# A change to a kernel

A Trainium2 kernel in raw Bass. Each change is traced through the code before it is run; then its result is given, and at the end why.

## The inputs

From the reference program:

~~~python
D_MODEL = 1024
BATCH = 1
SEQ = 256
DEPTH = 2
N_EVEN = (DEPTH + 1) // 2
N_ODD = DEPTH // 2
RMS_EPS = 1e-6
SSM_GROUP = 16
SSM_GROUPS = D_MODEL // SSM_GROUP
SSM_STATE = 64
SSM_CHUNK = 128
DT_MIN = 1e-3
DT_MAX = 1e-1
MLA_HEADS = 16
MLA_NOPE = 64
MLA_ROPE = 32
MLA_V = 64
MLA_QK = MLA_NOPE + MLA_ROPE
MLA_Q_RANK = 384
MLA_KV_RANK = 256
ROPE_THETA = 10000.0
Q_BLOCK = 128
FFN_DIM = 2816
N_EXPERTS = 8
TOP_K = 2
EXPERT_DIM = 1792
kernel_name = 'hybrid_s5_mla_moe_sandwich_adaln'
~~~

The reference program's inputs, by name, type and shape:

~~~text
x: float32 [1, 256, 1024]
c: float32 [1, 1024]
positions: int32 [1, 256]
norm_g: float32 [2, 4, 1024]
w_ada: float32 [2, 1024, 6144]
b_ada: float32 [2, 6144]
ssm_a_re: float32 [1, 64, 64]
ssm_a_im: float32 [1, 64, 64]
ssm_log_dt: float32 [1, 64]
ssm_b_re: float32 [1, 64, 64, 16]
ssm_b_im: float32 [1, 64, 64, 16]
ssm_c_re: float32 [1, 64, 16, 64]
ssm_c_im: float32 [1, 64, 16, 64]
ssm_d: float32 [1, 1024]
ssm_w_glu: float32 [1, 1024, 2048]
ffn_w_in: float32 [1, 1024, 5632]
ffn_w_out: float32 [1, 2816, 1024]
mla_w_in: float32 [1, 1024, 672]
mla_q_norm: float32 [1, 384]
mla_kv_norm: float32 [1, 256]
mla_w_uq: float32 [1, 384, 1536]
mla_w_ukv: float32 [1, 256, 2048]
mla_w_o: float32 [1, 1024, 1024]
moe_w_router: float32 [1, 1024, 8]
moe_b_router: float32 [1, 8]
moe_w_in: float32 [1, 8, 1024, 3584]
moe_w_out: float32 [1, 8, 1792, 1024]
~~~

## The kernel

This version passes the check below. Parts that the changes do not touch are left out, as marked.

~~~python
import math
from contextlib import ExitStack
import numpy as np
import concourse.bass as bass
from concourse import mybir
F32, F32R, I32, U32 = mybir.dt.float32, mybir.dt.float32r, mybir.dt.int32, mybir.dt.uint32
ALU, ACT, AX = mybir.AluOpType, mybir.ActivationFunctionType, mybir.AxisListType
P = 128
D = 1024
DT = D // P
SEQ = 256
TT = SEQ // P
# ... lines 13 to 18 left out
FSTEPS, MSTEPS = FFN // FB, ED // FB
H, NOPE, ROPE, VD = 16, 64, 32, 64
QK = NOPE + ROPE
QR, KR = 384, 256
PROJ = QR + KR + ROPE
# ... lines 24 to 57 left out
V_FFN = 8
V_MLA = V_FFN + 3 * FSTEPS
V_MOE = V_MLA + 12
V_ALL = V_MOE + 3 * MSTEPS * NE
RAW_OF_ADA = {n: r for r, (k, n) in enumerate(STREAM) if k == "ada"}
RAW_OF_W = {n: r for r, (k, n) in enumerate(STREAM) if k == "w"}
def loads_of(kind, n):
    if kind == "ada" or V_MLA <= n < V_MOE:
# ... lines 66 to 68 left out
    m, steps = (n - V_FFN, FSTEPS) if n < V_MLA else (n - V_MOE, MSTEPS * NE)
    return 1 if m == 3 * steps - 1 or (m >= 2 and (m + 1) % 3 == 2) else 2
RAW_COUNT, _slots = [], [0] * RING
for _r, (_k, _n) in enumerate(STREAM):
    _slots[_r % RING] += 16 * loads_of(_k, _n)
    RAW_COUNT.append(_slots[_r % RING])
def program(nc, x_in, c_in, pos_in, norm_g, w_ada, b_ada, a_re, a_im, log_dt, b_re, b_im, c_re, c_im, d_in,
# ... lines 76 to 78 left out
    with ctx:
# ... lines 80 to 93 left out
        S = at("s5_state", [P, 2, GI, NJ], 104)
# ... lines 95 to 128 left out
        PSQ = at("proj_squares", [P, 4, 512], 176)
# ... lines 130 to 140 left out
        PR = at("mla_proj", [P, TT, PROJ], 152)
        CQH = at("cq_hi", [P, 5, SEQ], 160, F32R)
        CQL = at("cq_lo", [P, 5, SEQ], 165, F32R)
# ... lines 144 to 151 left out
        C32 = at("cq_f32", [P, 5, SEQ], 176)
# ... lines 153 to 172 left out
        VY = at("v_y", [P, D], 164)
        VT = at("v_prod_t", [P, 2, 2, P], 168)
        VC = at("v_cols", [P, 2, TT], 170)
        VH = at("v_one_hot", [P, 2, TT, P], 176)
        kc = 204
        IDENT = at("ident", [P, P], kc)
        VEC = at("vec_t", [P, 88], kc + .5)
        MOD = at("mod_t", [P, NSEC, DT], kc + .875)
        CS = at("rope_cs", [P, 2, TT, HALF], kc + 1.25)
        ST = at("stats", [P, 32], kc + 1.5)
        CB = at("c_bcast", [P, DT, 32], kc + 1.625)
        MASK = at("mask", [P, SEQ], kc + 1.625)
        PT = at("one_hot_t", [P, SEQ], kc + 1.625)
        PTR = at("one_hot_tr", [P, SEQ], kc + 1.625, F32R)
        IOTA = at("iota", [P, P], kc + 2.625)
        IOTI = nc.alloc_sbuf_tensor_at("iota_i", [P, P], I32, offset=BASE + int(142 * KB))
        PS = ctx.enter_context(nc.psum_tensor("ps", [P, 8, 512], F32))
        LG = at("logits", [P, TT, NE], 200)
        M8 = at("top8", [P, TT, 8], 200.125)
        I8 = nc.alloc_sbuf_tensor_at("top8_idx", [P, TT, 8], U32, offset=BASE + int(200.25 * KB))
        IF = at("top_idx_f", [P, TT, 2], 200.375)
        WT = at("top_w", [P, 4, TT], 200.5)
        SEL = at("sel", [P, 2, TT, NE], 200.625)
        COMB = at("comb", [P, TT, NE], 200.875)
        MSK = at("chosen", [P, TT, NE], 201)
        SLOT = at("slot_of", [P, TT, NE], kc + 3.125)
        COMBP = at("comb_keep", [P, TT, NE], kc + 3.125 + 0.0625)
        POSI = nc.alloc_sbuf_tensor_at("pos_i", [P, TT], I32, offset=BASE + int((kc + 3.125 + 0.125) * KB))
        POSF = at("pos_f", [P, TT], kc + 3.125 + .15625)
        EPSC = at("eps_c", [P, 1], kc + 3.125 + .1875)
        WSL = at("slot_w", [P, 1], kc + 3.125 + .28125)
        CNT = nc.alloc_sbuf_tensor_at("expert_counts", [P, 16], I32, offset=BASE + int((kc + 3.125 + .3125) * KB))
        INVF = at("inv_freq", [P, HALF], kc + 3.125 + .21875)
        scr_gate = scratch("scr_gate", [4, D])
        scr_x = scratch("scr_x", [SEQ, D])
        raw_in = [sem(f"raw_in{i}") for i in range(RING)]
        row_in = [sem(f"row_in{i}") for i in range(2)]
        bias_in = [sem(f"bias_in{i}") for i in range(2)]
        gate_out = [sem(f"gate_out{i}") for i in range(4)]
        def sems(text):
            return [sem(n) for n in text.split()]
        ada_used, hi_done, lo_done, unit_used = sems("ada_used hi_done lo_done unit_used")
        at_ok, ident_ok, iota_ok, rows_in, a_in, bn_in, cn_in, x_ld, pos_ld = sems(
            "at_ok ident_ok iota_ok rows_in a_in bn_in cn_in x_ld pos_ld")
        vec_ps, vec_ok, ldt_ok, at_ps, ct_ps, ct_ok, cact_ok, cb_ok = sems(
            "vec_ps vec_ok ldt_ok at_ps ct_ps ct_ok cact_ok cb_ok")
        wide_ok, mrow_ok, mod_ps, mod_ok, gate_in, mask_ok = sems("wide_ok mrow_ok mod_ps mod_ok gate_in mask_ok")
        dch, ach, pch = sems("dve_chain act_chain pool_chain")
        dt_ok, tre_ok, ang_ok, fun_ok, bb_ok, shift_ok = sems("dt_ok tre_ok ang_ok fun_ok bb_ok shift_ok")
        rblk_ok, rt_ps, rt_ok, o_ok, strip_ps, strip_ok, m_zero, tab_ok = sems(
            "rblk_ok rt_ps rt_ok o_ok strip_ps strip_ok m_zero tab_ok")
        m_in = [sem(f"m_in{i}") for i in range(2)]
        n_ss, n_rt, n_tok, n_ps, n_f32, n_fa, n_hi, n_lo = sems("n_ss n_rt n_tok n_ps n_f32 n_fa n_hi n_lo")
        u_ps, u_ok, v_ps, s_ok, y_ps, yr_ok, yt_ok, zh_ok, zl_ok = sems(
            "u_ps u_ok v_ps s_ok y_ps yr_ok yt_ok zh_ok zl_ok")
# ... lines 228 to 235 stand in the diff
            "qk_ps qk_sb s_mm s_max e_ok pn_ok pt_ps pt_sb o_mm o_hi o_lo")
        rc_in, tri_ok, lg_ps, td_ok, te_ok, msk_ok, pos_ps, hot_ok, ovf_ok = sems(
            "rc_in tri_ok lg_ps td_ok te_ok msk_ok pos_ps hot_ok ovf_ok")
        g_mm, g_f32, g_hi, g_lo, e_silu, e_prod, t_ps, t_hi, t_lo, pt1_ps, pt1_sb, yh_ok, ysb_ok, sc_mm, acc_ok = sems(
            "g_mm g_f32 g_hi g_lo e_silu e_prod t_ps t_hi t_lo pt1_ps pt1_sb yh_ok ysb_ok sc_mm acc_ok")
        v_in = [sem(f"v_in{i}") for i in range(2)]
        v_used, v_hot, v_gps, v_x, v_gu, v_silu, v_prod, v_tps, v_t, v_y, v_sc, v_acc = sems(
            "v_used v_hot v_gps v_x v_gu v_silu v_prod v_tps v_t v_y v_sc v_acc")
        out_done = sem("out_done")
        def most_crowded(eng):
            eng.wait_ge(ovf_ok, 1)
            return eng.value_load(CNT[0:1, NE:NE + 1], min_val=0, max_val=SEQ)
        def second_passes(eng, most, body):
            passes = eng.alloc_register("passes")
            eng.reg_mov(passes, 0)
            with eng.If(most > P):
                with eng.Fori(0, NE) as e:
                    count = eng.value_load(CNT[0:1, bass.ds(e, 1)], min_val=0, max_val=SEQ)
                    with eng.If(count > P):
                        body(e, eng.snap(passes, min_val=0, max_val=3))
                        eng.reg_add(passes, passes, 1)
        def link(eng, s, box, ins):
            box[0] += 1
            ins.then_inc(s, 1)
            eng.wait_ge(s, box[0])
        block = ctx.enter_context(nc.Block())
        def wait_raw(eng, r):
            eng.wait_ge(raw_in[r % RING], RAW_COUNT[r])
        def step_piece(kind, s, w_in2, w_out2):
            if kind == "C":
                return "p (k n) -> p k n", dict(k=2), w_out2[s * FB:(s + 1) * FB, :].rearrange("(k p) n -> p k n", p=P)
            half = "AB".index(kind)
            src = w_in2.rearrange("(k p) (g n) -> p k g n", p=P, g=2)
            return ("p (k g n) -> p k g n", dict(k=4, g=2),
                    src[:, 4 * half:4 * half + 4, :, s * FB:(s + 1) * FB])
        def stream_step(m, steps):
            if m < 2:
                return 0, "AB"[m]
            if m == 3 * steps - 1:
                return steps - 1, "C"
            t, q = divmod(m + 1, 3)
            return (t, "AB"[q]) if q < 2 else (t - 1, "C")
        def unit_source(v):
            if v < V_FFN:
                return step_piece("AB"[v % 2], v // 2, w_glu, None)
            if v < V_MLA:
                t, kind = stream_step(v - V_FFN, FSTEPS)
                return step_piece(kind, t, ffn_in, ffn_out)
            if v < V_MOE:
                m = v - V_MLA
                if m < 3:
                    return "p (k n) -> p k n", dict(n=PROJ), \
                        mla_in.rearrange("(k p) n -> p k n", p=P)[:, 3 * m:min(3 * m + 3, DT), :]
                if m < 6:
                    return "p n -> p n", {}, w_uq[(m - 3) * P:(m - 2) * P, :]
# ... lines 291 to 297 left out
        def unit_width(v):
            m = v - V_MLA
            return (3, 3, 2)[m] * PROJ if 0 <= m < 3 else H * QK if 3 <= m < 6 else UNIT
# ... lines 301 to 327 left out
        def _(sp):
# ... lines 329 to 344 left out
            for r, (kind, n) in enumerate(STREAM[:RAW_OF_W[V_MOE + looped]]):
# ... lines 346 to 396 left out
        def _(pool):
            chain = [0]
            def link_(ins):
                link(pool, pch, chain, ins)
# ... lines 401 to 403 left out
            for g2 in range(2):
                for c, b in enumerate((b_re, b_im)):
# ... lines 406 to 418 left out
            pool.memset(EPSC[:, :], EPS).then_inc(iota_ok, 1)
# ... lines 420 to 466 left out
        def _(pe):
# ... lines 468 to 523 left out
            def keep_warm(n, bank):
                for i in range(n):
                    mm(PS[:, bank, 0:P], IDENT[:, :], IDENT[:, :], start=True, stop=True)
# ... lines 527 to 658 left out
            keep_warm(6, 7)
            for n in range(4):
                if n >= 2:
                    pe.wait_ge(glu_ok, TT * (n - 1))
                for half in range(2):
# ... lines 664 to 666 left out
                    for tt in range(TT):
# ... lines 668 to 673 left out
                        if tt == 1:
                            last.then_inc(unit_used, 1)
                        elif half == 1:
                            last.then_inc(glu_mm, 1)
            keep_warm(10, 7)
# ... lines 679 to 681 left out
            def ffn_down(t):
                v = V_FFN + (3 * t + 4 if t < FSTEPS - 1 else 3 * t + 2)
                wait_unit(v)
                w = unit(v, "p (k n) -> p k n", k=2)
                for ft in range(2):
                    f = 2 * t + ft
                    pe.wait_ge(f_lo, f + 1)
                    for tt in range(TT):
                        for dh in range(2):
                            last = mm3(PS[:, 2 * tt + dh, :], [x[:, f % 4, tt * P:(tt + 1) * P] for x in (GTH, GTL)],
                                       [x[:, ft, dh * 512:(dh + 1) * 512] for x in w], f == 0, f == 2 * FSTEPS - 1)
                        if f == 2 * FSTEPS - 1 and tt == 0:
                            last.then_inc(h_ps, 1)
                last.then_inc(unit_used, 1)
            pe.wait_ge(glu_ok, 8)
            for t in range(FSTEPS):
                va = V_FFN + 3 * t - (1 if t else 0)
                wait_unit(va)
                wait_unit(va + 1)
                wa, wb = [unit(v, "p (k g n) -> p k g n", k=4, g=2) for v in (va, va + 1)]
                for ft in range(2):
                    f = 2 * t + ft
                    if f >= 2:
                        pe.wait_ge(f_prod, f - 1)
                    for g in range(2):
                        for kt in range(DT):
                            w = wa if kt < 4 else wb
                            if f == 0 and g == 0:
                                pe.wait_ge(n_lo, kt + 1)
                            last = mm3(PS[:, 4 + f % 2, g * SEQ:(g + 1) * SEQ],
                                       [x[:, kt % 4, g, ft * P:(ft + 1) * P] for x in w],
                                       [x[:, kt, :] for x in (AH, AL)], kt == 0, kt == DT - 1)
                    last.then_inc(*((unit_used, 2) if ft else (f_mm, 1)))
                    if ft == 0 and t and t % 2 == 0 and 5 + t // 2 not in GATES:
                        mod_columns(5 + t // 2)
                if t:
                    ffn_down(t - 1)
                for n in range(26 + 2 * t, 26 + 2 * t + (ADA_PER_STEP(t) if t else 0)):
                    ada(n)
            ffn_down(FSTEPS - 1)
            for n in range(44, 48):
                ada(n)
            pe.wait_ge(wide_ok, NSEC)
            keep_warm(10, 7)
            norm_scaled(2, 4)
            pe.wait_ge(res_ok, 2 * TT)
            cols = ((0, QR), (QR, PROJ))
            for m in range(3):
                v = V_MLA + m
                wait_unit(v)
                w = unit(v, "p (k n) -> p k n", n=PROJ)
                for tt in range(TT):
                    for i, (c0, c1) in enumerate(cols):
                        for kt in range(3 * m, min(3 * m + 3, DT)):
                            if tt == 0 and i == 0:
# ... lines 737 to 761 stand in the diff
                for tt in range(TT):
                    if k == 0 and tt:
                        pe.wait_ge(q_sb, 6)
                    for b in range(4):
                        if k == 0 and tt == 0 and b == 2:
                            pe.wait_ge(q_sb, 2)
                        last = mm3(PS[:, (6 + 4 * tt + b) % 8, :], [x[:, 3 + k, tt * P:(tt + 1) * P] for x in (CQH, CQL)],
                                   [x[:, b * 512:(b + 1) * 512] for x in w], k == 0, k == 1)
                last.then_inc(unit_used, 1)
            pe.wait_ge(k_rope, 2 * TT)
            pe.wait_ge(q_rope, TT)
            def head_transpose(h):
                if h < 2:
                    pe.wait_ge(kv0_ok, 3 + 2 * h)
                    pe.wait_ge(kv1_ok, 1)
                if h == 2:
                    pe.wait_ge(kv0_ok, 8)
                    pe.wait_ge(kv1_ok, 8)
                if h >= 2:
                    pe.wait_ge(qk_sb, h - 1)
                for i, src in enumerate((Q, KF)):
                    for tt in range(TT):
                        last = tr(PS[0:QK, h % 2, (2 * i + tt) * P:(2 * i + tt + 1) * P], src[:, tt, h, :], IDENT[:, :])
                last.then_inc(qk_ps, 1)
            def head_scores(h):
                b = h % 2
                pe.wait_ge(qk_sb, h + 1)
                if h < 2:
                    pe.wait_ge(kv1_ok, 2 + 2 * h)
                if h >= 2:
                    pe.wait_ge(s_max, h - 1)
                mm(PS[:, 2 + b, 0:P], QKT[:, b, 0, 0:P], QKT[:, b, 1, 0:P], start=True, stop=True)
                mm(PS[:, 2 + b, P:3 * P], QKT[:, b, 0, P:], QKT[:, b, 1, :], start=True, stop=True).then_inc(s_mm, 1)
            def head_probs(h):
                b = h % 2
                pe.wait_ge(pn_ok, h + 1)
                if h >= 2:
                    pe.wait_ge(pt_sb, h - 1)
                for i in range(3):
                    last = tr(PS[:, 4 + b, i * P:(i + 1) * P], PB[:, h % 3, i * P:(i + 1) * P], IDENT[:, :])
                last.then_inc(pt_ps, 1)
            def head_values(h):
                b, pair = h % 2, h // 2
                pe.wait_ge(pt_sb, h + 1)
                if b == 0 and pair >= 2:
                    pe.wait_ge(o_lo, pair - 1)
                dst = PS[b * VD:(b + 1) * VD, 6 + pair % 2, 0:SEQ]
                mm(dst, VV[:, 0, h, :], PTB[:, b, 0:SEQ], start=True, stop=False)
                mm(dst[:, P:], VV[:, 1, h, :], PTB[:, b, SEQ:], start=False, stop=True).then_inc(o_mm, 1)
            for i in range(H + 4):
                if i < H:
                    head_transpose(i)
                if 0 <= i - 1 < H:
                    head_scores(i - 1)
                if 0 <= i - 4 < H:
# ... lines 817 to 820 left out
            for m in range(4):
                v = V_MLA + 8 + m
# ... lines 823 to 832 left out
                last.then_inc(unit_used, 1)
            keep_warm(20, 7)
# ... lines 835 to 841 left out
            keep_warm(8, 7)
# ... lines 843 to 896 left out
            def expert_down(i, tau, first, last_pair):
# ... lines 898 to 909 left out
                last.then_inc(unit_used, 1)
            def expert_pair(i, first, last_pair):
                for tau in range(2 * MSTEPS):
# ... lines 913 to 918 left out
                    for half, m in enumerate((a, b)):
# ... lines 920 to 927 left out
                        last.then_inc(unit_used, 1)
# ... lines 929 to 981 left out
        def _(act):
            chain = [0]
            def link_(ins):
                link(act, ach, chain, ins)
            af, cp = nc.scalar.activation, ACT.Copy
            done = [0]
            def split_to(v_end):
                while done[0] < v_end:
                    v = done[0]
                    slot, w = v % RING, unit_width(v)
                    wait_raw(act, RAW_OF_W[v])
                    if v >= RING:
                        act.wait_ge(unit_used, v - RING + 1)
                    af(HI[:, slot, 0:w], RAW[:, RAW_OF_W[v] % RING, 0:w], cp).then_inc(hi_done, 1)
                    done[0] += 1
            act.dma_start(LDT[64:96, :], log_dt.rearrange("(x g) -> g x", x=2),
                          allow_slow_non_contiguous=True).then_inc(a_in, 16)
            for i, a in enumerate((a_re, a_im)):
                act.dma_start(AROWS[32 * i:32 * i + 32, :, :], a.rearrange("(x g) p -> g x p", x=2)).then_inc(a_in, 16)
            for c, cc in enumerate((c_re, c_im)):
# ... lines 1002 to 1011 left out
            af(ST[:, 24:32], VEC[:, 72:80], ACT.Silu).then_inc(cact_ok, 1)
# ... lines 1013 to 1016 left out
            def norm_stats(m, src, junk):
                for tt in range(TT):
                    if m:
                        act.wait_ge(res_ok, (m - 1) * TT + tt + 1)
                    af(junk[:, tt, :], src[:, tt, :], ACT.Square, accum_out=ST[:, tt:tt + 1])\
                        .then_inc(n_ss, 1)
                    act.wait_ge(n_ss, TT * m + tt + 1)
                    af(ST[:, 6 + tt:7 + tt], ST[:, tt:tt + 1], ACT.Sqrt, bias=EPSC[:, :], scale=1.0 / D).then_inc(n_rt, 1)
            def zero_map(k):
                af(M[:, 16 * k:16 * k + 16, :], IDENT[:, :].unsqueeze(1).broadcast_to([P, 16, P]), cp, scale=0.0).then_inc(m_zero, 1)
# ... lines 1027 to 1032 left out
            def wide(s):
# ... lines 1034 to 1036 left out
                af(WIDE[:, s % 2, :], PS[:, (4 if s < 6 else 6) + s % 2, 0:256], cp).then_inc(wide_ok, 1)
# ... lines 1038 to 1041 left out
            def rt_copy(n):
                act.wait_ge(rt_ps, n + 1)
                af(RTC[n % 2][:, 4 * (n // 2):4 * (n // 2) + 4, :].rearrange("p g s -> p (g s)"), PS[:, 6 + n % 2, :], cp)\
                    .then_inc(rt_ok, 1)
            def norm_hi(m):
# ... lines 1047 to 1053 left out
                for dt in range(2):
                    act.wait_ge(n_f32, DT * m + dt + 1)
                    af(AH[:, dt, :], H32[:, dt, :], cp).then_inc(n_hi, 1)
                for n in range(2):
# ... lines 1058 to 1060 left out
                    if n:
                        act.wait_ge(n_f32, DT * m + DT)
                        af(AH[:, 4:6, :], H32[:, 4:6, :], cp).then_inc(n_hi, 2)
                    act.wait_ge(n_fa, 2 * m - 1 + n)
                    af(AH[:, 4 * n + 2:4 * n + 4, :], H32[:, 4 * n + 2:4 * n + 4, :], cp).then_inc(n_hi, 2)
            def strip_copies(part):
# ... lines 1067 to 1069 left out
                for g2 in range(2):
                    af(STRIPS[part][:, g2, :, :].rearrange("p a n -> p (a n)"), PS[:, 6 + g2, :], cp).then_inc(strip_ok, 1)
            def gelus(n):
# ... lines 1073 to 1075 left out
                af(AH[:, dt:dt + 2, :], H32[:, dt:dt + 2, :], cp).then_inc(zh_ok, 1)
            for n in range(16):
                rt_copy(n)
                if n == 1:
                    for c in range(2):
                        act.wait_ge(ct_ps, c + 1)
                        af(CT[:, c, :, :].rearrange("p g h -> p (g h)"), PS[:, c, :], cp).then_inc(ct_ok, 1)
# ... lines 1083 to 1090 left out
                if n == 11:
# ... lines 1092 to 1097 left out
                    for r in range(4):
                        af(U[:, :, :].rearrange("p (d g) j -> p g d j", g=8)[:, 2 * r:2 * r + 2, :, :],
                           PS[:, r, :].rearrange("p (a d j) -> p a d j", a=2, d=DT), cp).then_inc(u_ok, 1)
# ... lines 1101 to 1104 left out
            wide(4)
            strip_copies(1)
            m_blocks(act, 1, range(1, L, 2))
            wide(5)
            act.wait_ge(v_ps, 2)
            split_to(1)
            af(ST[:, 20:21], EPSC[:, :], ACT.Gelu_apprx_tanh)
            for n in range(4):
                gelus(n)
            split_to(2)
            act.dma_start(X[:, :, :], x_in[0].rearrange("(t p) n -> p t n", p=P)).then_inc(x_ld, 16)
            split_to(6)
            for n in range(4):
                for tt in range(TT):
                    act.wait_ge(*((glu_mm, n + 1) if tt == 0 else (unit_used, 2 * n + 2)))
                    if n >= 2:
                        act.wait_ge(glu_ok, TT * (n - 1))
                    af(SG[:, n % 2, tt, :], PS[:, 2 * (n % 2) + tt, FB:], ACT.Sigmoid).then_inc(sig_ok, 1)
                split_to(min(8 + 2 * n, V_FFN + 4))
            split_to(V_FFN + 4)
            def sqrt_ahead(n):
                af(ST[:, 20 + n:21 + n], EPSC[:, :], ACT.Sqrt)
            def residual_stats(n, rows, junk, ready):
                for tt in range(TT):
                    act.wait_ge(*ready[tt])
                    af(junk[tt], rows[tt], ACT.Square, accum_out=ST[:, 10 + tt:11 + tt]).then_inc(r_ss, 1)
                    act.wait_ge(r_ss, TT * n + tt + 1)
                    af(ST[:, 16 + tt:17 + tt], ST[:, 10 + tt:11 + tt], ACT.Sqrt, bias=EPSC[:, :], scale=1.0 / D).then_inc(r_rt, 1)
            banked = [PS[:, 2 * tt:2 * tt + 2, :].rearrange("p a n -> p (a n)") for tt in range(TT)]
            tok = [TOK[:, tt, :] for tt in range(TT)]
            sqrt_ahead(1)
            residual_stats(0, [TOK[:, tt, :] for tt in range(TT)], [SQ[:, :], SQ[:, :]], [(glu_ok, 7), (glu_ok, 8)])
            norm_stats(1, X, TOK)
            norm_hi(1)
            act.wait_ge(n_lo, DT)
            for t in range(FSTEPS):
                va = V_FFN + 3 * t - (1 if t else 0)
                for ft in range(2):
                    f = 2 * t + ft
                    split_to(va + 4 + ft if t else V_FFN + 3 + ft)
                    act.wait_ge(*((unit_used, va + 2) if ft else (f_mm, t + 1)))
                    if f >= 4:
                        act.wait_ge(f_prod, f - 3)
                    af(FS[:, f % 4, :], PS[:, 4 + f % 2, 0:SEQ], ACT.Silu).then_inc(f_silu, 1)
                    if ft == 0 and t:
                        split_to(va + 5)
                    act.wait_ge(f_prod, f + 1)
                    if f >= 4:
                        act.wait_ge(unit_used, V_FFN + 3 * (t - 2) + 5)
                    af(GTH[:, f % 4, :], FP[:, f % 4, :], cp).then_inc(f_hi, 1)
                split_to(va + 6 if t else V_FFN + 5)
                if t % 2 == 0 and t < FSTEPS - 1:
                    wide(6 + t // 2)
            sqrt_ahead(2)
            residual_stats(1, banked, tok, [(h_ps, 1), (unit_used, V_MLA)])
            wide(NSEC - 1)
# ... lines 1161 to 1179 stand in the diff
                act.wait_ge(p_f32, i + 1)
                af(CQH[:, i, :], C32[:, i, :], cp).then_inc(p_hi, 1)
            split_to(V_MLA + 11)
            act.wait_ge(unit_used, V_MLA + 6)
            act.wait_ge(x_out, 16)
            for tt in range(TT):
                if tt == 1:
                    act.wait_ge(k_rope, 2 * TT)
                for b in range(3):
                    af(Q[:, tt, :, :].rearrange("p h d -> p (h d)")[:, b * 512:(b + 1) * 512], PS[:, 3 * tt + b, :], cp)\
                        .then_inc(q_sb, 1)
            split_to(V_MLA + 12)
            af(ST[:, 23:24], EPSC[:, :], ACT.Exp)
            act.wait_ge(unit_used, V_MLA + 8)
            def kv_copy(b, value):
                kv = PS[:, (6 + b) % 8, :].rearrange("p (h d) -> p h d", h=4)
                if value:
                    af(VV[:, 0, 4 * b:4 * b + 4, :], kv[:, :, NOPE:], cp).then_inc(kv0_ok, 1)
                else:
                    af(KF[:, 0, 4 * b:4 * b + 4, 0:NOPE], kv[:, :, 0:NOPE], cp).then_inc(kv0_ok, 1)
            for b, value in ((0, 0), (2, 0), (2, 1), (3, 0), (3, 1)):
                kv_copy(b, value)
            for i in range(H + 5):
                if i == 1:
                    for b, value in ((1, 0), (0, 1), (1, 1)):
                        kv_copy(b, value)
                if i < H:
                    act.wait_ge(qk_ps, i + 1)
                    if i >= 2:
                        act.wait_ge(s_mm, i - 1)
                    af(QKT[:, i % 2, :, :].rearrange("p a s -> p (a s)"), PS[0:QK, i % 2, :], cp).then_inc(qk_sb, 1)
                h = i - 2
                if 0 <= h < H:
                    b = h % 3
                    act.wait_ge(s_max, h + 1)
                    for tt in range(TT):
                        pr = PB[:, b, 0:P] if tt == 0 else PB[:, b, P:]
                        last = af(pr, pr, ACT.Exp, bias=ST[:, 2 * b + tt:2 * b + tt + 1], scale=SCALE,
                                  accum_out=ST[:, 6 + 2 * b + tt:7 + 2 * b + tt])
                    last.then_inc(e_ok, 1)
                h = i - 5
                if h >= 0 and h % 2:
                    act.wait_ge(o_mm, h + 1)
                    af(OTH[:, h // 2, :], PS[:, 6 + (h // 2) % 2, 0:SEQ], cp).then_inc(o_hi, 1)
            act.dma_start(X[:, :, :], scr_x.rearrange("(t p) n -> p t n", p=P)).then_inc(x_ld, 16)
            split_to(V_MOE + 2)
            sqrt_ahead(3)
            residual_stats(2, banked, tok, [(h_ps, 2), (unit_used, V_MOE)])
            norm_stats(3, X, TOK)
            split_to(V_MOE + 4)
            af(ST[:, 23:24], EPSC[:, :], ACT.Exp)
            act.wait_ge(td_ok, 1)
            af(WT[:, 1, :], WT[:, 0, :], ACT.Exp).then_inc(te_ok, 1)
            def gather_columns(e, b, r, first=False, bank=7):
                act.wait_ge(g_mm, e * 2 + r + 1)
# ... lines 1235 to 1241 left out
                af(XEH[:, b, 4 * r:4 * r + 4, :].rearrange("p a s -> p (a s)"),
                   XE32[:, 4 * r:4 * r + 4, :].rearrange("p a s -> p (a s)"), cp).then_inc(g_hi, 1)
            def weighted_rows(e, b, first, last_expert):
                act.wait_ge(unit_used, e * (3 * MSTEPS) + (V_MOE + 3 * MSTEPS + (0 if last_expert else 2)))
# ... lines 1246 to 1249 left out
                af(YH[:, :], PS[:, 2 * b:2 * b + 2, :].rearrange("p a n -> p (a n)"), cp,
                   scale=WSL[:, 0:1]).then_inc(yh_ok, 1)
            def slot_rows(e, first):
# ... lines 1253 to 1255 left out
                af(PTR[:, :], PS[:, 7, 0:SEQ], cp)
                af(WSL[:, 0:1], PS[:, 7, SEQ:SEQ + 1], cp).then_inc(pt1_sb, 1)
            def split_moe(i, m):
# ... lines 1259 to 1261 left out
                act.wait_ge(unit_used, moe_at(i, m) - RING + 1)
                af(HI[:, (V_MOE + m) % RING, :], RAW[:, (RAW_OF_W[V_MOE] + m) % RING, :], cp).then_inc(hi_done, 1)
            def products_hi(i, tau, first):
                t = i * (2 * MSTEPS) + tau
                act.wait_ge(t_ps, t + 1)
                if not (first and tau < 2):
                    act.wait_ge(unit_used, moe_at(i, moe_units(first, False, tau - 2)[2]) + 1)
                af(EGH[:, tau % 2, :, :].rearrange("p a s -> p (a s)"), PS[:, 6, 0:2 * P], cp).then_inc(t_hi, 1)
            def expert_pair(i, first, last_pair):
                for tau in range(2 * MSTEPS):
# ... lines 1272 to 1285 left out
                    act.wait_ge(unit_used, moe_at(i, moe_units(first, last_pair, tau)[1]) + 1)
# ... lines 1287 to 1293 left out
            split_to(V_MOE + EARLY - 1)
            gather_columns(0, 0, 0, first=True)
            split_to(V_MOE + EARLY)
# ... lines 1297 to 1302 left out
            def second_pass(e, k):
# ... lines 1304 to 1307 left out
                af(VY[:, :], PS[:, 0:2, :].rearrange("p a n -> p (a n)"), cp).then_inc(v_y, 1)
# ... lines 1309 to 1316 left out
            act.wait_ge(x_out, 16)
# ... lines 1318 to 1320 left out
        def _(dve):
            chain = [0]
            v_ = nc.vector
            def link_(ins):
                link(dve, dch, chain, ins)
            tt_, ts_, stt = v_.tensor_tensor, v_.tensor_scalar, v_.scalar_tensor_tensor
            done = [0]
            def split_to(v_end):
                while done[0] < v_end:
                    v = done[0]
                    slot, w = v % RING, unit_width(v)
                    dve.wait_ge(hi_done, v + 1)
                    tt_(LO[:, slot, 0:w], RAW[:, RAW_OF_W[v] % RING, 0:w], HI[:, slot, 0:w].bitcast(F32), ALU.subtract)\
                        .then_inc(lo_done, 1)
                    done[0] += 1
            def cmul(out, x, y, t):
# ... lines 1337 to 1340 left out
                tt_(out[0], out[0], t[0], ALU.subtract)
# ... lines 1342 to 1370 left out
            for i, f in enumerate((1.0, 0.5, float(L), 1.0, float(L))):
# ... lines 1372 to 1381 left out
            v_.tensor_copy(CB[:, :, :], ST[:, 24:32].unsqueeze(2).broadcast_to([P, DT, 32])).then_inc(cb_ok, 1)
# ... lines 1383 to 1398 left out
            link_(tt_(sm(29), sm(29), sm(30), ALU.subtract))
# ... lines 1400 to 1417 left out
            def r_block(r):
# ... lines 1419 to 1432 left out
                tt_(o[0], o[0], t[0], ALU.subtract).then_inc(rblk_ok, 1)
# ... lines 1434 to 1454 left out
            def norm_rows(m, src, dst):
                for tt in range(TT):
                    dve.wait_ge(n_rt, TT * m + tt + 1)
                    link_(v_.reciprocal(ST[:, 8 + tt:9 + tt], ST[:, 6 + tt:7 + tt]))
                    ts_(dst[:, tt, :], src[:, tt, :], ST[:, 8 + tt:9 + tt], None, ALU.mult).then_inc(n_tok, 1)
# ... lines 1460 to 1462 left out
            def norm_scale(m):
                for tt in range(TT):
                    dve.wait_ge(n_rt, TT * m + tt + 1)
                    link_(v_.reciprocal(ST[:, 8 + tt:9 + tt], ST[:, 6 + tt:7 + tt]))
                    ts_(TOK[:, tt, 0:P], IDENT[:, :], ST[:, 8 + tt:9 + tt], None, ALU.mult).then_inc(n_tok, 1)
# ... lines 1468 to 1472 left out
            def norm_lo(m, dt, n=1):
                dve.wait_ge(n_hi, DT * (m - 1) + dt + n)
                tt_(AL[:, dt:dt + n, :], H32[:, dt:dt + n, :], AH[:, dt:dt + n, :].bitcast(F32), ALU.subtract).then_inc(n_lo, n)
# ... lines 1476 to 1489 left out
            def o_part(q):
# ... lines 1491 to 1502 left out
                tt_(dst[0], dst[0], t0, ALU.subtract)
                return stt(out=dst[1], in0=dst[1], scalar=-1.0, in1=t1, op0=ALU.mult, op1=ALU.subtract)
# ... lines 1505 to 1528 left out
            for n, q in enumerate([*range(GI // 4), None]):
# ... lines 1530 to 1539 left out
            for hf in range(2):
# ... lines 1541 to 1550 left out
                link_(tt_(gim, gim, t, ALU.subtract))
# ... lines 1552 to 1560 left out
                link_(tt_(sr, sr, t, ALU.subtract))
                link_(tt_(t, g0, sin, ALU.mult))
                tt_(si, si, t, ALU.add).then_inc(s_ok, 1)
            def skip_term(hf):
                for k, q in enumerate((hf, hf + 2)):
                    src = PS[:, q, :]
                    v_.transpose(YR[:, 2 * q:2 * q + 2, :, :].rearrange("p d t j -> p (d t j)"), src).then_inc(yr_ok, 1)
                for k, q in enumerate((hf, hf + 2)):
# ... lines 1569 to 1572 left out
            def z_lo(n):
                dt = Y_ORDER[2 * n]
                dve.wait_ge(zh_ok, n + 1)
                tt_(AL[:, dt:dt + 2, :], H32[:, dt:dt + 2, :], AH[:, dt:dt + 2, :].bitcast(F32), ALU.subtract).then_inc(zl_ok, 2)
            dve.wait_ge(y_ps, 3)
            skip_term(0)
            split_to(1)
            mod_rows(4)
            dve.wait_ge(y_ps, 4)
            skip_term(1)
            for n in range(4):
                z_lo(n)
            split_to(2)
            mod_columns(4)
            mod_rows(5)
            split_to(6)
            for n in range(4):
                for tt in range(TT):
                    dve.wait_ge(sig_ok, 2 * n + tt + 1)
                    tt_(TOK[:, tt, n * FB:(n + 1) * FB], PS[:, 2 * (n % 2) + tt, 0:FB], SG[:, n % 2, tt, :], ALU.mult)\
                        .then_inc(glu_ok, 1)
                split_to(min(8 + 2 * n, V_FFN + 4))
            split_to(V_FFN + 4)
            def residual(n, rows, ready):
                dve.wait_ge(gate_in, 16 * (n + 1))
                def gated(tt):
                    dve.wait_ge(*ready[tt])
                    return tt_(RES[:, tt, :], rows[tt], GROW[:, :], ALU.mult)
                if n in (0, 3):
                    gated(0)
                for tt in range(TT):
                    if n in (0, 3):
                        last = gated(1) if tt == 0 else None
                    else:
                        last = gated(tt)
                    if last is not None:
                        link_(last)
                    dve.wait_ge(r_rt, TT * n + tt + 1)
                    link_(v_.reciprocal(ST[:, 18 + tt:19 + tt], ST[:, 16 + tt:17 + tt]))
                    stt(out=X[:, tt, :], in0=RES[:, tt, :], scalar=ST[:, 18 + tt:19 + tt], in1=X[:, tt, :],
                        op0=ALU.mult, op1=ALU.add).then_inc(res_ok, 1)
            banked = [PS[:, 2 * tt:2 * tt + 2, :].rearrange("p a n -> p (a n)") for tt in range(TT)]
            dve.wait_ge(x_ld, 32)
            residual(0, [TOK[:, tt, :] for tt in range(TT)], [(glu_ok, 7), (glu_ok, 8)])
            norm_scale(1)
            norm_columns(1)
            for t in range(FSTEPS):
                va = V_FFN + 3 * t - (1 if t else 0)
                for ft in range(2):
                    f = 2 * t + ft
                    split_to(va + 4 + ft if t else V_FFN + 3 + ft)
                    dve.wait_ge(f_silu, f + 1)
                    if f >= 4:
                        dve.wait_ge(f_hi, f - 3)
                    tt_(FP[:, f % 4, :], FS[:, f % 4, :], PS[:, 4 + f % 2, SEQ:2 * SEQ], ALU.mult).then_inc(f_prod, 1)
                    if ft == 0 and t:
                        split_to(va + 5)
                    dve.wait_ge(f_hi, f + 1)
                    tt_(GTL[:, f % 4, :], FP[:, f % 4, :], GTH[:, f % 4, :].bitcast(F32), ALU.subtract).then_inc(f_lo, 1)
                    if ft == 1 and t % 2:
                        mod_rows(6 + t // 2)
                    if ft == 1 and t and t % 2 == 0 and 5 + t // 2 not in GATES:
                        mod_columns(5 + t // 2)
                split_to(va + 6 if t else V_FFN + 5)
            residual(1, banked, [(r_ss, TT + 1), (r_ss, TT + 2)])
# ... lines 1638 to 1644 stand in the diff
            for tt in range(TT):
                last = ts_(ROT[:, 0, tt, :], INVF[:, :], POSF[:, tt:tt + 1], None, ALU.mult)
# ... lines 1647 to 1665 stand in the diff
            def rotate(dst, src, tt, n):
                sh = [P, n, HALF]
                cos, sin = [CS[:, i, tt, :].unsqueeze(1).broadcast_to(sh) for i in range(2)]
                x1, x2 = src[:, :, 0:HALF], src[:, :, HALF:]
                r = [RTM[:, i, 0:n, :] for i in range(4)]
                tt_(r[0], x1, cos, ALU.mult)
                tt_(r[1], x2, sin, ALU.mult)
                tt_(r[2], x1, sin, ALU.mult)
                link_(tt_(r[3], x2, cos, ALU.mult))
                tt_(dst[:, :, 0:HALF], r[0], r[1], ALU.subtract)
                return tt_(dst[:, :, HALF:], r[2], r[3], ALU.add)
            for tt in range(TT):
                kr = PR[:, tt, QR + KR:].unsqueeze(1)
                link_(rotate(kr, kr, tt, 1))
                v_.tensor_copy(KF[:, tt, :, NOPE:], kr.broadcast_to([P, H, ROPE])).then_inc(k_rope, 2)
            dve.wait_ge(k_rope, 4)
            split_to(V_MLA + 11)
            for tt in range(TT):
                if tt:
                    dve.wait_ge(q_rope, tt)
                dve.wait_ge(q_sb, 3 * (tt + 1))
                qr = Q[:, tt, :, NOPE:]
                rotate(qr, qr, tt, H).then_inc(q_rope, 1)
            split_to(V_MLA + 12)
            dve.wait_ge(unit_used, V_MLA + 8)
            for b in range(4):
                kv = PS[:, 2 + b, :].rearrange("p (h d) -> p h d", h=4)
                v_.tensor_copy(KF[:, 1, 4 * b:4 * b + 4, 0:NOPE], kv[:, :, 0:NOPE]).then_inc(kv1_ok, 1)
                v_.tensor_copy(VV[:, 1, 4 * b:4 * b + 4, :], kv[:, :, NOPE:]).then_inc(kv1_ok, 1)
            dve.wait_ge(mask_ok, 1)
            dve.wait_ge(q_rope, 2)
            for i in range(H + 5):
                h = i - 3
                if 0 <= h < H:
                    b = h % 3
                    dve.wait_ge(e_ok, h + 1)
                    link_(v_.reciprocal(ST[:, 18 + 2 * b:20 + 2 * b], ST[:, 6 + 2 * b:8 + 2 * b]))
                    ts_(PB[:, b, 0:P], PB[:, b, 0:P], ST[:, 18 + 2 * b:19 + 2 * b], None, ALU.mult)
                    ts_(PB[:, b, P:], PB[:, b, P:], ST[:, 19 + 2 * b:20 + 2 * b], None, ALU.mult).then_inc(pn_ok, 1)
                h = i - 1
                if 0 <= h < H:
                    b = h % 3
                    dve.wait_ge(s_mm, h + 1)
                    if h >= 3:
                        dve.wait_ge(pt_ps, h - 2)
                    for tt in range(TT):
                        c0, c1 = (0, P) if tt == 0 else (P, 3 * P)
                        last = v_.tensor_tensor_reduce(
                            out=PB[:, b, c0:c1], in0=PS[:, 2 + h % 2, c0:c1], in1=MASK[:, P if tt == 0 else 0:],
                            scale=1.0, scalar=3 * NEG, op0=ALU.add, op1=ALU.max, accum_out=ST[:, 12 + 2 * b + tt:13 + 2 * b + tt])
                    link_(last)
                    ts_(ST[:, 2 * b:2 * b + 2], ST[:, 12 + 2 * b:14 + 2 * b], -SCALE, None, ALU.mult).then_inc(s_max, 1)
                h = i - 3
                if 0 <= h < H:
                    dve.wait_ge(pt_ps, h + 1)
                    if h >= 2:
# ... lines 1722 to 1724 left out
                if h >= 0 and h % 2:
                    dve.wait_ge(o_hi, h // 2 + 1)
                    tt_(OTL[:, h // 2, :], PS[:, 6 + (h // 2) % 2, 0:SEQ], OTH[:, h // 2, :].bitcast(F32), ALU.subtract)\
# ... lines 1728 to 1739 left out
            split_to(V_MOE + 2)
# ... lines 1741 to 1755 left out
            tt_(WT[:, 0, :], M8[:, :, 1], M8[:, :, 0], ALU.subtract).then_inc(td_ok, 1)
# ... lines 1757 to 1773 left out
            split_to(V_MOE + 3)
# ... lines 1775 to 1777 left out
            def gather_lo(e, b, r):
                dve.wait_ge(g_hi, e * 2 + r + 1)
                q = slice(4 * r, 4 * r + 4)
                tt_(XEL[:, b, q, :], XE32[:, q, :], XEH[:, b, q, :].bitcast(F32), ALU.subtract).then_inc(g_lo, 1)
            def weighted_lo(e, b):
                dve.wait_ge(yh_ok, e + 1)
                stt(out=YL[:, :], in0=PS[:, 2 * b:2 * b + 2, :].rearrange("p a n -> p (a n)"), scalar=WSL[:, 0:1],
                    in1=YH[:, :].bitcast(F32), op0=ALU.mult, op1=ALU.subtract).then_inc(ysb_ok, 1)
# ... lines 1786 to 1793 left out
            def split_moe(i, m):
# ... lines 1795 to 1798 left out
                tt_(LO[:, slot, :], RAW[:, (RAW_OF_W[V_MOE] + m) % RING, :], HI[:, slot, :].bitcast(F32), ALU.subtract)\
                    .then_inc(lo_done, 1)
            def products_lo(i, tau):
                dve.wait_ge(t_hi, i * (2 * MSTEPS) + tau + 1)
                tt_(EGL[:, tau % 2, :, :].rearrange("p a s -> p (a s)"), PS[:, 6, 0:2 * P],
                    EGH[:, tau % 2, :, :].rearrange("p a s -> p (a s)").bitcast(F32), ALU.subtract).then_inc(t_lo, 1)
# ... lines 1805 to 1835 left out
            link_(v_.tensor_reduce(ST[:, 20:21], PS[:, 3, 0:NE], AX.X, ALU.max))
            v_.tensor_copy(CNT[:, NE:NE + 1], ST[:, 20:21]).then_inc(ovf_ok, 1)
            most = most_crowded(dve)
            split_to(V_MOE + EARLY - 1)
            gather_lo(0, 0, 0)
            split_to(V_MOE + EARLY)
# ... lines 1842 to 1899 left out
~~~

## The check

Each version is built for the chip and then run in the instruction-level simulator with its race detector on. The run must end, and the outputs must be finite and agree with the reference within bounds. A version can fail by a data race, a semaphore race, a deadlock, NaN or inf, wrong values, a read of memory that it has not written, or a refusal by the build. The simulator fills memory that was never written with NaN and refuses most reads of bytes that still belong to an earlier tile.

## Change 1, to the kernel above

~~~diff
--- before.py
+++ after.py
@@ -228,8 +228,8 @@
         glu_mm, sig_ok, glu_ok = sems("glu_mm sig_ok glu_ok")
         r_ss, h_ps, r_rt, res_ok = sems("r_ss h_ps r_rt res_ok")
         f_mm, f_silu, f_prod, f_hi, f_lo = sems("f_mm f_silu f_prod f_hi f_lo")
-        x_out, p_sb, p_rt, p_nrm, p_ps, p_f32, p_hi, p_lo = sems(
-            "x_out p_sb p_rt p_nrm p_ps p_f32 p_hi p_lo")
+        x_out, p_mm, p_sb, p_rt, p_nrm, p_ps, p_f32, p_hi, p_lo = sems(
+            "x_out p_mm p_sb p_rt p_nrm p_ps p_f32 p_hi p_lo")
         cs_arg, cs_ok, q_sb, q_rope, k_rope, kv0_ok, kv1_ok = sems(
             "cs_arg cs_ok q_sb q_rope k_rope kv0_ok kv1_ok")
         qk_ps, qk_sb, s_mm, s_max, e_ok, pn_ok, pt_ps, pt_sb, o_mm, o_hi, o_lo = sems(
@@ -737,25 +737,30 @@
                                 pe.wait_ge(n_lo, DT + kt + 1)
                             last = mm3(PS[:, 2 * tt + i, 0:c1 - c0], [x[:, kt, tt * P:(tt + 1) * P] for x in (AH, AL)],
                                        [x[:, kt - 3 * m, c0:c1] for x in w], kt == 0, kt == DT - 1)
+                    if m == 2 and tt == 0:
+                        last.then_inc(p_mm, 1)
                 last.then_inc(unit_used, 1)
-            keep_warm(30, 4)
+            keep_warm(14, 4)
             pe.wait_ge(p_nrm, TT)
             for i in range(5):
                 for tt in range(TT):
                     last = tr(PS[:, (6, 7, 5)[i // 2], (i % 2) * SEQ + tt * P:(i % 2) * SEQ + (tt + 1) * P],
                               PR[:, tt, i * P:(i + 1) * P], IDENT[:, :])
                 last.then_inc(p_ps, 1)
-            pe.wait_ge(p_lo, 5)
             for k in range(3):
+                pe.wait_ge(p_lo, k + 1)
                 v = V_MLA + 3 + k
                 wait_unit(v)
                 w = unit(v, "p n -> p n")
                 for tt in range(TT):
+                    if k == 0 and tt == 1:
+                        pe.wait_ge(p_f32, 5)
                     for b in range(3):
                         last = mm3(PS[:, 3 * tt + b, :], [x[:, k, tt * P:(tt + 1) * P] for x in (CQH, CQL)],
                                    [x[:, b * 512:(b + 1) * 512] for x in w], k == 0, k == 2)
                 last.then_inc(unit_used, 1)
             for k in range(2):
+                pe.wait_ge(p_lo, 4 + k)
                 v = V_MLA + 6 + k
                 wait_unit(v)
                 w = unit(v, "p n -> p n")
@@ -1161,19 +1166,17 @@
             norm_stats(2, X, TOK)
             act.dma_start(scr_x.rearrange("(t p) n -> p t n", p=P), X[:, :, :]).then_inc(x_out, 16)
             norm_hi(2)
-            split_to(V_MLA + 6)
             act.wait_ge(cs_arg, 1)
             af(CS[:, 1, :, :], ROT[:, 2, :, :], ACT.Sin)
             af(CS[:, 0, :, :], ROT[:, 3, :, :], ACT.Sin).then_inc(cs_ok, 1)
-            act.wait_ge(unit_used, V_MLA + 3)
+            af(ST[:, 23:24], EPSC[:, :], ACT.Sqrt)
+            split_to(V_MLA + 6)
             for tt in range(TT):
-                af(PR[:, tt, 0:QR], PS[:, 2 * tt, 0:QR], cp)
-                af(PR[:, tt, QR:], PS[:, 2 * tt + 1, 0:PROJ - QR], cp)
-            for tt in range(TT):
-                af(PSQ[:, 2 * tt, 0:QR], PS[:, 2 * tt, 0:QR], ACT.Square, accum_out=ST[:, tt:tt + 1])
-                last = af(PSQ[:, 2 * tt + 1, 0:KR], PS[:, 2 * tt + 1, 0:KR], ACT.Square, accum_out=ST[:, 2 + tt:3 + tt])
-            last.then_inc(p_sb, 1)
-            act.wait_ge(p_sb, 1)
+                act.wait_ge(*((p_mm, 1) if tt == 0 else (unit_used, V_MLA + 3)))
+                af(PSQ[:, 2 * tt, 0:QR], PS[:, 2 * tt, 0:QR], ACT.Square, accum_out=ST[:, tt:tt + 1]).then_inc(p_sb, 1)
+                af(PSQ[:, 2 * tt + 1, 0:KR], PS[:, 2 * tt + 1, 0:KR], ACT.Square, accum_out=ST[:, 2 + tt:3 + tt])\
+                    .then_inc(p_sb, 1)
+            act.wait_ge(p_sb, 2 * TT)
             af(ST[:, 4:6], ST[:, 0:2], ACT.Sqrt, bias=EPSC[:, :], scale=1.0 / QR)
             af(ST[:, 6:8], ST[:, 2:4], ACT.Sqrt, bias=EPSC[:, :], scale=1.0 / KR).then_inc(p_rt, 1)
             for i in range(5):
@@ -1638,7 +1641,6 @@
             norm_scale(2)
             norm_columns(2)
             mod_rows(NSEC - 1)
-            split_to(V_MLA + 6)
             dve.wait_ge(pos_ld, 16)
             dve.wait_ge(iota_ok, 1)
             link_(v_.tensor_copy(POSF[:, :], POSI[:, :]))
@@ -1647,19 +1649,28 @@
             link_(last)
             link_(reduce_angle(ROT[:, 2, :, :], ROT[:, 0, :, :], ROT[:, 1, :, :], 0.0))
             reduce_angle(ROT[:, 3, :, :], ROT[:, 0, :, :], ROT[:, 1, :, :], 0.25).then_inc(cs_arg, 1)
+            split_to(V_MLA + 6)
+            for tt in range(TT):
+                for i, (c0, c1) in enumerate(((0, QR), (QR, PROJ))):
+                    dve.wait_ge(p_sb, 2 * tt + i + 1)
+                    last = v_.tensor_copy(PR[:, tt, c0:c1], PS[:, 2 * tt + i, 0:c1 - c0])
+            link_(last)
             dve.wait_ge(p_rt, 1)
             link_(v_.reciprocal(ST[:, 8:12], ST[:, 4:8]))
             for tt in range(TT):
                 q, kv = PR[:, tt, 0:QR], PR[:, tt, QR:QR + KR]
                 ts_(q, q, ST[:, 8 + tt:9 + tt], None, ALU.mult)
                 ts_(kv, kv, ST[:, 10 + tt:11 + tt], None, ALU.mult).then_inc(p_nrm, 1)
+            def latent_lo(i):
+                dve.wait_ge(p_hi, i + 1)
+                tt_(CQL[:, i, :], C32[:, i, :], CQH[:, i, :].bitcast(F32), ALU.subtract).then_inc(p_lo, 1)
             for i in range(5):
                 dve.wait_ge(p_ps, min(i - i % 2 + 2, 5))
                 ts_(C32[:, i, :], PS[:, (6, 7, 5)[i // 2], (i % 2) * SEQ:(i % 2 + 1) * SEQ], VEC[:, 80 + i:81 + i], None,
                     ALU.mult).then_inc(p_f32, 1)
-            for i in range(5):
-                dve.wait_ge(p_hi, i + 1)
-                tt_(CQL[:, i, :], C32[:, i, :], CQH[:, i, :].bitcast(F32), ALU.subtract).then_inc(p_lo, 1)
+                if i:
+                    latent_lo(i - 1)
+            latent_lo(4)
             dve.wait_ge(p_lo, 5)
             dve.wait_ge(cs_ok, 1)
             dve.wait_ge(gate_out[3], 16)
~~~

### Trace

1. The diff in order.
 - Semaphore list: `p_mm` is added, one more semaphore.
 - PE projection: `p_mm` is incremented on the last matmul of m=2, tt=0 (banks 0 and 1). `keep_warm` on bank 4 falls from 30 to 14.
 - PE q and kv products: `p_lo` is waited on piecewise, k+1 and then 4+k. `p_f32 >= 5` is waited on before banks 3, 4, 5.
 - ACT: `split_to(V_MLA + 6)` moves behind the two `Sin`, and a throwaway `Sqrt` writes ST[:,23]. The PR copies leave ACT. The squares write PSQ after `p_mm` (tt=0) or `unit_used` (tt=1), and `p_sb` counts to 4.
 - DVE: the split moves behind `cs_arg`. PR is now copied from banks 0 to 3 by DVE. C32 and CQL work is interleaved.

2. `p_mm`. Projection loops run m, tt, i, kt. At m=2 kt takes 6 and 7, and kt=7 is `kt == DT - 1`, the stop. For tt=0, i=0 fills bank 0 and i=1 fills bank 1, and `last` is then the final product into bank 1. Matmuls complete in program order (the Trainium skill, "TensorE: Matmul & The Clock Gate"), so count 1 covers both banks. PE goes on with tt=1 in banks 2 and 3. ACT opens `PS[:, 2 * tt, 0:QR]` with tt=0, banks 0 and 1 only. Its tt=1 part waits for `unit_used >= V_MLA + 3`, the last matmul of bank 3. No bank is shared in flight. `p_mm` has one increment and one waiting value.

3. Do ACT and DVE read one bank together? The skill page "PSUM — Partial Sum Buffer" counts even two reads of one bank as a collision.
 - ACT: bank 0 gives p_sb=1, bank 1 gives 2, bank 2 gives 3, bank 3 gives 4.
 - DVE: the wait is `2 * tt + i + 1`, so 1, 2, 3, 4 before banks 0, 1, 2, 3.
 DVE enters bank b only once the ACT square of b has completed, and ACT never returns to it. The following Sqrt instructions read ST and EPSC, no bank of PS. `p_sb` has only ACT as a source, on a FIFO engine, so each threshold has one meaning.

4. Statistics. The squares put q sums in ST 0 and 1 and kv sums in ST 2 and 3. `act.wait_ge(p_sb, 2 * TT)` waits for 4, all four accumulator writes. The Sqrt pair writes ST 4:8 and raises `p_rt`, and DVE's reciprocal waits on it. Every scalar is ordered.

5. PR under its new writer. Widths are 384 and 288, and 384 + 288 = 672 = PROJ, so both tt rows are fully written. The column range 640:672 for the rope part is inside the second copy. `link_(last)` waits for the final copy, which on a FIFO engine stands behind the other three. The in-place `ts_` follows, each kv scaling increments `p_nrm`, and PE transposes only at 2. The later `kr` read is on DVE, behind the same link.

6. Does writing PR or PSQ early hit bytes that PE still reads? PR is 152 to 157.25 KB and PSQ is 176 to 184 KB. With `p_mm` alone met, PE may still read AH, AL and the weight slots for tt=1. H32 is safe: PE waited for all `n_lo` of this norm before kt=7 of tt=0. The scaled identity in TOK is also read before. The addresses of AH, AL and the rings are among the left-out lines; nothing printed puts them on 152 or 176. This point stays open. C32 overlaps PSQ at 176, but C32 is written after `p_ps`, which follows `p_nrm` and `p_rt`, hence after all squares.

7. The moved split: can ACT and DVE now block each other? ACT waits for `cs_arg` before producing HI for V_MLA+2 onward. DVE reaches `cs_arg` through norm columns, `mod_rows`, `pos_ld` and `iota_ok`. Of those, the printed ones that need ACT (`n_hi`, wide rows) sit earlier in ACT's program. PE can already do the MLA units split at the end of the FFN: va = V_FFN+29 at t=10, and va+6 = V_MLA+2, so units 0 and 1. After `cs_arg`, ACT splits to V_MLA+6. RING's definition is left out; ring 4 would ask for `unit_used` V_MLA+2 at v = V_MLA+5. PE gives that after m=1, and even this value does not require m=2.

8. Check on that count: the unchanged `split_to(V_MLA + 11)` precedes the Q copies. With ring 4, v = V_MLA+10 would need V_MLA+7, which needs `q_sb` 6 from later ACT code. The passing kernel cannot contain that cycle, so RING is at least 5, and step 7 becomes looser: V_MLA+1 for ring 5. DVE follows with `hi_done`, and ACT does not wait on its LO before the squares. PE m=2 gets its unit, raises `p_mm`, and the chain moves.

9. The extra `Sqrt` on ST[:,23:24]. EPSC was written by Pool and already serves as the bias of earlier ACT norms. ST 23 is not read in this region: residual uses 10, 11 and 16 to 19, norm 0, 1 and 6 to 9. The later `Exp` to the same column comes behind `act.wait_ge(p_sb, 2 * TT)`, which waits for ACT squares that follow this `Sqrt`. DVE's attention reciprocals on 22:24 run after `e_ok`. The value is never consumed.

10. DVE interleave by hand.
 - i=0: wait p_ps 2, C32[0], p_f32=1.
 - i=1: C32[1], p_f32=2, then `latent_lo(0)` waits p_hi 1, which ACT gives after p_f32 1.
 - i=2: wait p_ps 4, C32[2], then `latent_lo(1)` waits p_hi 2.
 - i=4: wait 5, C32[4], p_f32=5, `latent_lo(3)`, and finally `latent_lo(4)`.
 Each wait on ACT asks for a column whose `p_f32` was already issued. PE's five transposes need nothing further from DVE.

11. PE early start. At k=0, p_lo >= 1 gives CQH[0] and CQL[0]. Banks 0, 1, 2 are written; their earlier readers, ACT squares and DVE copies, precede p_nrm. Before tt=1, `p_f32 >= 5` covers the DVE read of bank 5 (i=4). Banks 3 and 4 have no reader left. At k=1 and 2 the waits are 2 and 3. DVE can reach p_f32=5 without anything PE does after the transposes, so there is no cycle. The kv products wait 4 and 5 and read columns 3 and 4. Banks 6 and 7 are free since p_f32 was 5. Banks 0 and 1 keep `q_sb` 2, and banks 2 to 5 keep `q_sb` 6.

12. A lost ordering: formerly `unit_used` V_MLA+6 implied p_lo=5, now only p_lo=3. ACT may write Q while DVE still reads C32[3:5] and CQH[3:5], or writes CQL[3:5]. Does Q lie there? Its address is left out. ACT waits for `x_out` before Q and for `k_rope` before Q[:,1]. The latter is consistent with Q's second 6 KB row lying on PR (152 to 157.25), in which case Q ends below 164 and cannot reach C32 at 176. CQH[3:5] starts at 163, and PE still reads it during the Q copies in both versions, so Q must be clear of the CQ columns. Before tt=1 of Q, `k_rope` 4 also implies that DVE passed p_lo 5. So only Q[:,0] against C32 stays unproved, and the printed waits give no sign of that overlap.

13. `keep_warm(14, 4)` still follows m=2, which needs LO of V_MLA+2, produced after `mod_rows(NSEC - 1)`. Bank 4 has the same readers behind it. No data depends on the number of trips.

14. Forecast: no certain fault was found. The riskiest new access is DVE and ACT taking turns in banks 0 to 3 while PE fills the others, closed by `dve.wait_ge(p_sb, 2 * tt + i + 1)` together with `p_mm`. The reuse of bank 5 is closed by `pe.wait_ge(p_f32, 5)`. What remains is a possible race through unseen addresses (steps 6 and 12). A pass is expected.

Verdict before the run: it passes the check (chance of passing: 80 in 100).

### Result

The version passed the check. It also gave the right result on a Trainium2 chip.

## Why change 1 passed

A near version failed with a data race:

~~~text
PsumBankConflict: PSUM bank conflict (core 0): DVE READ(ps) and the earlier PE WRITE(ps) both use PSUM bank 5, partitions 0-31, and nothing orders them: the earlier instruction is PE instruction #2726 and engine DVE is only synchronized with PE instructions through #2708.
Prior Instruction I-4288 :  PE Matmult out=[dt.float32@ps_set+2560:[[4096, 128], [1, 512]]] in=[dt.float32r@w_hi_50_set+5120:[[12288, 128], [1, 512]], dt.float32r@cq_lo_107_set+128:[[1280, 128], [1, 128]]] start_tensor_calc=False stop_tensor_calc=False tile_size=(128, 128) tile_position=(0, 0)  update:S[unit_used]++1
[cut]
~~~

From that version to this one:

~~~diff
--- before.py
+++ after.py
@@ -754,4 +754,6 @@
                 w = unit(v, "p n -> p n")
                 for tt in range(TT):
+                    if k == 0 and tt == 1:
+                        pe.wait_ge(p_f32, 5)
                     for b in range(3):
                         last = mm3(PS[:, 3 * tt + b, :], [x[:, k, tt * P:(tt + 1) * P] for x in (CQH, CQL)],
~~~

The tight spot is PSUM bank 5. DVE reads it for column i = 4, `PS[:, (6, 7, 5)[i // 2], ...]`, while PE starts the q products on `p_lo` alone. At k = 0 that means `p_lo` >= 1, which DVE reaches after C32[1], before C32[4]. PE's write for tt = 1, b = 2 goes to bank 3 * 1 + 2 = 5.

The line that keeps this right is `pe.wait_ge(p_f32, 5)`, placed before tt = 1 of k = 0. `p_f32` reaches 5 only when the i = 4 read has completed. Banks 0 to 2 at tt = 0 need no such wait. DVE reaches 5 with nothing from PE beyond the transposes, so no cycle forms.

The near version lacks just these two lines. Its message names a PE Matmult at ps+2560, which is 5 * 512, bank 5, with stationary operand cq_lo+128: k = 0, tt = 1. The `unit_used` increment marks it as the last product of k = 0. The DVE reader is not named; it is likely the C32[4] read. The message says that nothing orders the two. The Trainium skill's PSUM page says that the hardware neither arbitrates nor stalls two engines on one bank and quadrant, but raises an error.

The trace in hindsight. The forecast was right. Step 11 decided it, with the wait on `p_f32` before banks 3, 4 and 5; step 10 supplied the absence of a cycle. Step 14 ranks the squares in banks 0 to 3 above it and names bank 5 second.

Step 3 is false in "ACT never returns to it": ACT reads banks 0 to 5 again for Q through `PS[:, 3 * tt + b, :]`, after `unit_used` reaches V_MLA + 6. Step 10 is false in "PE's five transposes": 5 columns times 2 tt make 10, with five `p_ps` increments.

Steps 6, 7, 8 and 12 rested on left-out addresses or RING. The race detector's pass settles the doubts of steps 6 and 12 for the simulator; the chip run gave the right result.

To carry over. When one wait for a whole stage is split into per-column waits, list every PSUM bank that the consumer now writes early, and check that the last read of each by another engine is still waited for.
